# A change to a kernel

A Trainium2 kernel in Tile. Each change is traced through the code before it is run; then its result is given, and at the end why.

## The inputs

From the reference program:

~~~python
D_MODEL = 1024
BATCH = 1
SEQ = 1024
DEPTH = 1
CHUNK = 64
EPS = 1e-6
SSD_WIDTH = D_MODEL
SSD_HEAD_DIM = 64
SSD_HEADS = SSD_WIDTH // SSD_HEAD_DIM
SSD_GROUPS = 2
SSD_STATE = 128
SSD_CONV = 4
SSD_XBC = SSD_WIDTH + 2 * SSD_GROUPS * SSD_STATE
SC_WIDTH = D_MODEL
SC_GROUPS = 16
SC_CONV = 3
MIX_WIDTH = SSD_WIDTH + SC_WIDTH
IN_SIZES = (SSD_WIDTH, SSD_XBC, SSD_HEADS, SC_WIDTH, SC_WIDTH, SC_WIDTH)
IN_COLS = SSD_WIDTH + SSD_XBC + SSD_HEADS + 3 * SC_WIDTH
FFN_HIDDEN = 2816
FFN_CONV = 3
DT_MIN = 0.001
DT_MAX = 0.1
kernel_name = "hybrid_ssd_shortconv_adaln_block"
_first_inputs = setup_inputs
_narrow_inputs = setup_inputs
~~~

The reference program's inputs, by name, type and shape:

~~~text
x: float32 [1, 1024, 1024]
c: float32 [1, 1024]
w_ada: float32 [1, 1024, 6144]
b_ada: float32 [1, 6144]
norm1_w: float32 [1, 1024]
w_in: float32 [1, 1024, 5648]
ssd_conv_w: float32 [1, 4, 1536]
ssd_conv_b: float32 [1, 1536]
dt_bias: float32 [1, 16]
a_log: float32 [1, 16]
d_skip: float32 [1, 16]
ssd_norm_w: float32 [1, 1024]
sc_conv_w: float32 [1, 3, 1024]
sc_norm_w: float32 [1, 1024]
w_out: float32 [1, 2048, 1024]
norm2_w: float32 [1, 1024]
w_up: float32 [1, 1024, 5632]
ffn_conv_w: float32 [1, 3, 5632]
ffn_conv_b: float32 [1, 5632]
w_down: float32 [1, 2816, 1024]
final_norm_w: float32 [1024]
~~~

## The kernel

This version passes the check below. Parts that the changes do not touch are left out, as marked.

~~~python
from contextlib import ExitStack
import numpy as np
import concourse.bass as bass
import concourse.tile as tile
from concourse import mybir
from concourse._compat import with_exitstack
F32 = mybir.dt.float32
F32R = mybir.dt.float32r
I32 = mybir.dt.int32
AF = mybir.ActivationFunctionType
ALU = mybir.AluOpType
P = 128
T = 1024
D = 1024
ND = D // P
NT = T // P
NH = 16
HD = 64
NF = 22
EPS = 1e-6
CH = NT * NH
V_N1, V_CW, V_CB, V_SW, V_SN, V_YN, V_N2 = 0, 8, 56, 68, 92, 100, 108
V_FW, V_FB, V_C, V_BA = 116, 248, 292, 300
NV = 348
C_ID, C_CC, C_IN, C_SU, C_ON, C_SEL, C_SI = 0, 128, 256, 384, 512, 640, 672
NC = 688
@with_exitstack
def block_kernel(ctx: ExitStack, tc: tile.TileContext, x, crow, w_adat, w_m, w_z, w_dt,
                 w_out, w_up, w_down, vecs, rows, fnw, consts, out):
    nc = tc.nc
    PSUM = bass.MemoryType.PSUM
    left, right = "left", "right"
    pc = ctx.enter_context(tc.tile_pool(name="pc", bufs=1, side=left))
    ph = tc.alloc_tile_pool(name="ph", bufs=32, side=left)
    pw = tc.alloc_tile_pool(name="pw", bufs=4, side=left)
    pt = tc.alloc_tile_pool(name="pt", bufs=4, side=left)
    psm = ctx.enter_context(tc.tile_pool(name="psm", bufs=2, side=right))
    pd = ctx.enter_context(tc.tile_pool(name="pd", bufs=1, space=bass.MemoryType.DRAM))
    pg = ctx.enter_context(tc.tile_pool(name="pg", bufs=2, space=PSUM))
    ps = ctx.enter_context(tc.tile_pool(name="ps", bufs=4, space=PSUM))
    uid = [0]
    def nm(s):
        uid[0] += 1
        return f"{s}{uid[0]}"
    def big():
        return pg.tile([P, T], F32, tag="pg", name=nm("pg"))
    def bank():
        return ps.tile([P, 512], F32, tag="ps", name=nm("ps"))
    def hhalf(dt=F32R):
        return ph.tile([P, 512], dt, tag="H", name=nm("H"))
    def hpage():
        return hhalf(), hhalf()
    def small(dt=F32):
        return psm.tile([P, 512], dt, tag="sm", name=nm("sm"))
    def tpage(dt=F32):
        return pt.tile([P, T], dt, tag="T", name=nm("T"))
    def halves(page):
        return page[:, 0:512], page[:, 512:]
    def rawpage():
        return pw.tile([P, 1024], F32, tag="raw", bufs=3, name=nm("raw"))
    vec = pc.tile([P, NV], F32, name="vec")
    cst = pc.tile([P, NC], F32, name="cst")
    rw = pc.tile([P, 3, NH], F32, name="rw")
    ident = cst[:, C_ID:C_ID + P]
    ones = cst[:, C_ON:C_ON + P]
    def col(i):
        return vec[:, i:i + 1]
    def rsqrt(src, n, inv, space=None):
        def t_():
            return space.pop() if space else pc.tile([P, n], F32, tag=f"rs{n}", bufs=8,
                                                     name=nm("rs"))
# ... lines 72 to 86 left out
        return y
    def split(hi, lo, src, scale=None, eng=None):
        if scale is None:
            nc.scalar.activation(hi, src, AF.Copy)
            (eng or nc.vector).tensor_tensor(lo, src, hi.bitcast(F32), op=ALU.subtract)
        else:
            nc.scalar.activation(hi, src, AF.Copy, scale=scale)
            nc.vector.scalar_tensor_tensor(lo, src, scale, hi.bitcast(F32), op0=ALU.mult,
                                           op1=ALU.subtract)
    def mm3(o, ah, al, bh, bl, start, stop):
        nc.tensor.matmul(o, ah, bh, start=start, stop=False)
        nc.tensor.matmul(o, ah, bl, start=False, stop=False)
        nc.tensor.matmul(o, al, bh, start=False, stop=stop)
    def gemm_ct(w, hT, lT):
        o = big()
        wh = w[0].rearrange("p (k c) -> p k c", c=P)
        wl = w[1].rearrange("p (k c) -> p k c", c=P)
        for hf in range(2):
            s = slice(hf * 512, hf * 512 + 512)
            for k in range(ND):
                mm3(o[:, s], wh[:, k, :], wl[:, k, :], hT[k][hf], lT[k][hf],
                    k == 0, k == ND - 1)
        return o
    def load_w(src, fold=None, pool=None):
        raw = rawpage()
        nc.sync.dma_start(raw, src)
        if fold is not None:
            r2 = raw.rearrange("p (k c) -> p k c", c=512)
            nc.vector.tensor_tensor(r2, r2, fold.unsqueeze(1).to_broadcast([P, 2, 512]),
                                    op=ALU.mult)
        pool = pool or pw
        h = pool.tile([P, 1024], F32R, tag="wh", bufs=None if pool is pw else 2, name=nm("wh"))
        l = pool.tile([P, 1024], F32R, tag="wl", bufs=None if pool is pw else 2, name=nm("wl"))
        split(h, l, raw)
        return h, l
    def crow_in(t):
        nc.sync.dma_start(t, crow.partition_broadcast(P))
        nc.scalar.activation(t, t, AF.Silu)
        return t
    def mod_tile(name):
        return pc.tile([P, ND], F32, name=name)
    def mod_sum(t, sec, k, cr, raw=None):
        raw = rawpage() if raw is None else raw
        nc.sync.dma_start(raw, w_adat[sec * ND + k])
        nc.vector.scalar_tensor_tensor(raw, raw, 1.0, cr, op0=ALU.mult, op1=ALU.mult,
                                       accum_out=t[:, k:k + 1])
    def mod_shift(t, k, n, sec):
        b = V_BA + sec * ND + k
        nc.vector.tensor_tensor(t[:, k:k + n], t[:, k:k + n], vec[:, b:b + n], op=ALU.add)
    def mod_scale(t, k, n, sec, nv):
        mod_shift(t, k, n, sec)
        nc.vector.scalar_tensor_tensor(t[:, k:k + n], t[:, k:k + n], 1.0,
                                       vec[:, nv + k:nv + k + n], op0=ALU.add, op1=ALU.mult)
    def gate_out(t, sec):
        mod_shift(t, 0, ND, sec)
        o = bank()
        nc.tensor.transpose(o[:ND, 0:P], t, ident)
        gt = pc.tile([ND, P], F32, tag="gt", name=nm("gt"))
        nc.scalar.activation(gt, o[:ND, 0:P], AF.Copy)
        gd = pd.tile([D], F32, name=nm("gd"))
        nc.sync.dma_start(gd.rearrange("(k p) -> k p", p=P), gt)
        return gd
    px = tc.alloc_tile_pool(name="px", bufs=1, side=right)
    X = px.tile([P, NT, D], F32, name="X")
    a1 = tc.alloc_tile_pool(name="a1", bufs=1, side=left)
    ssq = pc.tile([P, NT], F32, name="ssq")
    A1c, sh1 = mod_tile("A1c"), mod_tile("sh1")
    b1p = mod_tile("b1p")
    def bcpage():
        return a1.tile([P, T], F32, tag="BC", bufs=4, name=nm("bc"))
    def mod1(k):
        mod_sum(A1c, 1, k, cr, bcpage())
        nc.vector.tensor_scalar(A1c[:, k:k + 1], A1c[:, k:k + 1], b1p[:, k:k + 1], col(V_N1 + k),
                                op0=ALU.add, op1=ALU.mult)
        mod_sum(sh1, 0, k, cr, bcpage())
        nc.gpsimd.tensor_tensor(sh1[:, k:k + 1], sh1[:, k:k + 1], col(V_BA + k), op=ALU.add)
    def xload(q):
        for c in range(q * 4, q * 4 + 4):
            nc.sync.dma_start(X[:, c, :], x[c * P:(c + 1) * P, :])
    def xnorm(q):
        for c in range(q * 4, q * 4 + 4):
            junk = a1.tile([P, D], F32, tag="seg", bufs=2, name=nm("junk"))
# ... lines 169 to 183 left out
    nc.sync.dma_start(vec, vecs)
    nc.gpsimd.tensor_scalar(b1p, vec[:, V_BA + ND:V_BA + 2 * ND], 1.0, None, op0=ALU.add)
    xnorm(0)
    mod1(0)
# ... lines 188 to 195 left out
    def gpart(j, k, q):
        s = slice(q * 512, q * 512 + 512)
        ks = slice(k * P, (k + 1) * P)
        mm3(g8[j][:, s], w8[j][0][:, ks], w8[j][1][:, ks], hT[k][q], lT[k][q],
            k == 0, k == ND - 1)
    for k in range(ND):
# ... lines 202 to 204 left out
        for q in range(2):
            s = slice(q * 512, q * 512 + 512)
            o = bank()
            for i in range(4):
                nc.tensor.transpose(o[:, i * P:(i + 1) * P],
# ... lines 210 to 214 left out
        if k == 0:
# ... lines 216 to 218 left out
            wdr = a1.tile([P, ND, NH], F32, tag="cb", bufs=2, name="wdr")
# ... lines 220 to 222 left out
    for k in range(ND):
        for q in range(2):
            gpart(1, k, q)
    odt = [bank(), bank()]
    for k in range(ND):
        for q in range(2):
# ... lines 229 to 233 left out
    px = tc.alloc_tile_pool(name="px2", bufs=4, side=right, reuse_waits="tile")
    def xquarter(dt=F32):
        return px.tile([P, 4, 512], dt, tag="xq", name=nm("xq"))
    xq = [[xquarter(), xquarter()] for g in range(2)]
    def xv(c, g):
        return xq[g][c // 4][:, c % 4, :]
    dts = a1.tile([2 * NH, T], F32, tag="seg", bufs=2, name="dts")
    for hf in range(2):
        nc.vector.tensor_copy(dts[:, hf * 512:hf * 512 + 512], odt[hf][:2 * NH, :])
    o = bank()
    for c in range(NT):
        nc.tensor.matmul(o[:, c * NH:(c + 1) * NH], dts[:, c * P:(c + 1) * P],
                         cst[:2 * NH, C_SI:C_SI + NH], start=True, stop=True)
    def sm(name):
        return pc.tile([P, CH], F32, name=name)
    def hb(a):
        return a.unsqueeze(1).to_broadcast([P, NT, NH])
    def v3(a):
        return a.rearrange("p (c h) -> p c h", h=NH)
    dt, ccv, Ein, Dec, Cd = sm("dt"), sm("ccv"), sm("Ein"), sm("Dec"), sm("Cd")
    aneg = pc.tile([P, NH], F32, name="aneg")
# ... lines 255 to 272 left out
    nc.vector.tensor_tensor(v3(ac), v3(dt), hb(aneg), op=ALU.mult)
    o = bank()
    for i, cc in enumerate((C_CC, C_IN, C_SU, C_ON)):
        nc.tensor.matmul(o[:, i * P:(i + 1) * P], cst[:, cc:cc + P], ac, start=True, stop=True)
    nc.vector.tensor_copy(ccv, o[:, 0:P])
    ncv = sm("ncv")
    nc.vector.tensor_scalar(ncv, o[:, 0:P], -1.0, None, op0=ALU.mult)
    for i, d in ((1, Ein), (2, Dec), (3, Cd)):
        nc.scalar.activation(d, o[:, i * P:(i + 1) * P], AF.Exp)
    o = bank()
    nc.tensor.transpose(o[:, 0:P], ccv, ident)
    nc.scalar.activation(ccT, o[:, 0:P], AF.Copy)
    ccd = pd.tile([CH * P], F32, name="ccd")
    nc.sync.dma_start(ccd.rearrange("(p t) -> p t", t=P), ccT)
    B = [None, None]
    Cm = [None, None]
    def to_time(t, j):
        for q in range(2):
            o = bank()
            for i in range(4):
                c = q * 4 + i
                nc.tensor.transpose(o[:, i * P:(i + 1) * P], t[:, c * P:(c + 1) * P], ident)
            nc.scalar.activation(xq[j // 4][q][:, :, j % 4 * P:(j % 4 + 1) * P],
                                 o.rearrange("p (c d) -> p c d", d=P), AF.Copy)
    late = []
    def flush():
        while late:
            late.pop(0)()
# ... lines 301 to 317 left out
    NQ = NF // 2
    tdn = [[pd.tile([P, T], F32, name=f"tdn{i}{q}") for q in range(2)] for i in range(NQ)]
    def sub(o, i0, i1, eng=None):
        (eng or nc.vector).tensor_tensor(o, i0, i1, op=ALU.subtract)
    def combine(i, src, dst, pages):
        pages0 = pages
        if i % 2 == 0 or pages:
            pages = pages or [a1.tile([P, T], F32, tag="seg", bufs=2, name=nm("cmb")) for q in range(2)]
            (a, c), (b, d) = [halves(t) for t in pages]
            io = [(t, slice(0, T), q) for q, t in enumerate(pages)]
        else:
            a, b, c = [a1.tile([P, 512], F32, tag="st", bufs=3, name=nm("cmb")) for q in range(3)]
            d = a1.tile([P, 512], F32, tag="xd", bufs=1, name=nm("cmb"))
            io = [(t, slice(h * 512, h * 512 + 512), q) for t, h, q in
                  ((a, 0, 0), (b, 0, 1), (d, 1, 1), (c, 1, 0))]
        for t, s, q in io:
            nc.sync.dma_start(t, src[q][:, s])
        eng = nc.gpsimd if pages0 else None
        sub(a, b, a, eng)
        sub(b, d, b)
        sub(d, d, a, eng)
        sub(c, c, d)
        for t, s, q in io:
            nc.sync.dma_start(dst[q][:, s], t)
    tout = [[pd.tile([P, T], F32, name=f"tout{i}{q}") for q in range(2)] for i in range(8)]
    cmb = list(range(NQ + 8))
    tmv = [[pd.tile([P, T], F32, name=f"tmv{k}{q}") for q in range(2)] for k in range(4)]
    def whole(o, k, q):
        nc.vector.tensor_tensor(o, hT[k][q].bitcast(F32), lT[k][q].bitcast(F32), op=ALU.add)
    def combine_h(k):
        a, b = halves(tpage())
        c, d = small(), small()
        whole(a, k, 1)
# ... lines 351 to 359 left out
    def combine_w(i, pages=None):
        w, t = (w_out, tout[i]) if i < 8 else (w_down, tdn[i - 8])
        m = i if i < 8 else i - 8
        combine(i, [w[0, m], w[1, m]], t, pages)
    g1, g2 = mod_tile("g1"), mod_tile("g2")
    NCMB = (1, 1, 2, 1, 2, 1, 2, 1, 2, 1)
    for n, j in enumerate((10, 11, 0, 1, 2, 3, 4, 5, 6, 7)):
        g = gemm_ct(load_w(w_m[j]), hT, lT)
        flush()
        xbc(j, g)
        for i in [cmb.pop(0) for _ in range(NCMB[n])]:
            combine_w(i)
        if n in (1, 3, 5, 7):
            combine_h(n // 2)
    state = [None, None]
    def ssd(c, g):
        cs = slice(c * P, (c + 1) * P)
        xg = xv(c, g)
        i0 = c * NH + g * 8
        seg = a1.tile([P, 8, P], F32, tag="seg", bufs=2, name=nm("seg"))
        nc.sync.dma_start(seg.rearrange("p h t -> p (h t)"),
                          ccd[i0 * P:(i0 + 8) * P].partition_broadcast(P))
        nc.vector.tensor_tensor(seg, seg, ccv[:, i0:i0 + 8].unsqueeze(2).to_broadcast([P, 8, P]),
                                op=ALU.min)
        for h in range(8):
            nc.scalar.activation(seg[:, h, :], seg[:, h, :], AF.Exp,
                                 bias=ncv[:, i0 + h:i0 + h + 1])
        o = bank()
        nc.tensor.matmul(o[:, 0:P], B[g][:, cs], Cm[g][:, cs], start=True, stop=True)
        nc.tensor.transpose(o[:, P:2 * P], B[g][:, cs], ident)
        cb = a1.tile([P, P], F32, tag="cb", bufs=2, name=nm("cb"))
        nc.vector.tensor_tensor(cb, o[:, 0:P], cst[:, C_IN:C_IN + P], op=ALU.mult)
        bt = a1.tile([P, P], F32, tag="bt", bufs=2, name=nm("bt"))
        nc.scalar.activation(bt, o[:, P:2 * P], AF.Copy)
        nc.vector.tensor_tensor(seg, seg, cb.unsqueeze(1).to_broadcast([P, 8, P]),
                                op=ALU.mult)
        def hv(a):
            return a.rearrange("p (h d) -> p h d", d=HD)
        def hc(a):
            return a[:, i0:i0 + 8].unsqueeze(2).to_broadcast([P, 8, HD])
        xd = a1.tile([P, 512], F32, tag="xd", bufs=1, name=nm("xd"))
        nc.vector.tensor_tensor(hv(xd), hv(xg), hc(dt), op=ALU.mult)
        y = bank()
        for h in range(8):
            nc.tensor.matmul(y[:, h * HD:(h + 1) * HD], seg[:, h, :],
                             xd[:, h * HD:(h + 1) * HD], start=True, stop=True)
        nc.gpsimd.tensor_tensor(hv(xg), hv(xg),
                                rw[:, 2, g * 8:g * 8 + 8].unsqueeze(2).to_broadcast(
                                    [P, 8, HD]), op=ALU.mult)
        nc.vector.tensor_tensor(xg, y, xg, op=ALU.add)
        if c > 0:
            yo = bank()
            nc.tensor.matmul(yo, Cm[g][:, cs], state[g], start=True, stop=True)
            tp = small()
            nc.vector.tensor_tensor(hv(tp), hv(yo), hc(Ein), op=ALU.mult)
            nc.vector.tensor_tensor(xg, xg, tp, op=ALU.add)
        if c < NT - 1:
            dx = small()
            nc.gpsimd.tensor_tensor(hv(dx), hv(xd), hc(Dec), op=ALU.mult)
            so = bank()
            nc.tensor.matmul(so, bt, dx, start=True, stop=True)
            ns = a1.tile([P, 512], F32, tag="st", bufs=3, name=nm("st"))
            if c == 0:
                nc.scalar.activation(ns, so, AF.Copy)
            else:
                nc.gpsimd.tensor_tensor(hv(ns), hv(state[g]), hc(Cd), op=ALU.mult)
                nc.vector.tensor_tensor(ns, so, ns, op=ALU.add)
            state[g] = ns
    flush()
    npage = [0]
    cur = [None]
    pv = [None]
    wts = {}
    def w_half():
        if cur[0] is None:
            n = npage[0]
            npage[0] += 1
            pool, nb = (pv[0], 1) if pv[0] and n % 5 == 4 else (pw, None)
            h, l = [pool.tile([P, 1024], F32R, tag=t, bufs=nb, name=nm(t)) for t in ("wh", "wl")]
            cur[0] = (h[:, 512:], l[:, 512:])
            return h[:, 0:512], l[:, 0:512]
        r, cur[0] = cur[0], None
        return r
    def prep(p, srcs, s3_tile, two, sums, early=None):
        rg, rv = rawpage(), rawpage()
        W = wts[p] = {}
        nc.sync.dma_start(rg, srcs[0])
        nc.sync.dma_start(rv, srcs[1])
        a11, a12 = halves(rg)
        a21, a22 = halves(rv)
        s3 = []
        def sp(name, src, eng=early):
            def f():
                W[name] = w_half()
                split(W[name][0], W[name][1], src if src is not None else s3[0], eng=eng)
            return f
        def sub3():
            s3.append(s3_tile())
            sums.tensor_tensor(s3[0], a11, a21, op=ALU.subtract)
        def tt(o, i0, i1, op):
            return lambda: sums.tensor_tensor(o, i0, i1, op=op)
        first = [sp("A11", a11, None)] + ([sp("A12", a12, None)] if two else [])
        rest = [sub3, tt(a21, a21, a22, ALU.add), tt(a11, a21, a11, ALU.subtract),
                sp("S2", a11), sp("S1", a21), sp("S3", None)]
        if not two:
            rest.append(sp("A12", a12))
        rest += [sp("A22", a22), tt(a12, a12, a11, ALU.subtract), sp("S4", a12)]
        if p == ("s", 0):
            rest[5:] = rest[7:] + rest[5:7]
        return first + rest
    spairs = []
    for j in range(0, 8, 2):
        spairs += [(20 + j, 28 + j), (21 + j, 29 + j), (12 + j, 13 + j)]
    NS = len(spairs)
    def prep_s(p):
        return prep(("s", p), [w_m[i] for i in spairs[p]],
                    lambda: psc[0].tile([P, 512], F32, tag="t3", bufs=1, name=nm("s3")), p < 2,
                    nc.gpsimd if p > 3 else nc.vector)
    psc = [None]
    grow = pc.tile([P, D], F32, name="grow")
    yss = pc.tile([P, 2 * NT], F32, name="yss")
    A2c, sh2 = mod_tile("A2c"), mod_tile("sh2")
    ysd = [pd.tile([P, T], F32, name=f"ysd{j}") for j in range(8)]
    OPS = {n: [None] * 4 for n in ("B11", "B21", "T1", "T2", "T3", "T4", "B22")}
    def load_grow(gd):
        nc.sync.dma_start(grow, gd.partition_broadcast(P))
    def ssd_norm(g):
        r = rsqrt(yss[:, g * NT:(g + 1) * NT], NT, 1.0 / 512)
        for c in range(NT):
            nc.vector.tensor_scalar(xv(c, g), xv(c, g), r[:, c:c + 1], None, op0=ALU.mult)
    def ssd_tile(j, t):
        g, js = j // 4, slice(j % 4 * P, (j % 4 + 1) * P)
        for q in range(2):
            o = bank()
            for i in range(4):
                nc.tensor.transpose(o[:, i * P:(i + 1) * P], xv(q * 4 + i, g)[:, js], ident)
            nc.scalar.activation(t[:, q * 512:q * 512 + 512], o, AF.Copy, scale=col(V_YN + j))
        nc.sync.dma_start(ysd[j], t)
    def pair_ops(k, raw, h, l):
        nc.sync.dma_start(raw, tmv[k][0])
        split(h, l, raw)
        for i, n in enumerate(("T2", "T1")):
            OPS[n][k] = h[:, i * 512:i * 512 + 512], l[:, i * 512:i * 512 + 512]
    def quarter_pages():
        t = xquarter(F32R).rearrange("p a b -> p (a b)")
        return t[:, 0:T], t[:, T:]
    for g in range(2):
        wz = [load_w(w_z[g, i]) for i in range(4)]
        for tg in range(4):
            for i in range(2):
                ssd(tg * 2 + i, g)
            os_ = halves(big())
            for k in range(ND):
                wh = wz[k // 2][0][:, (k % 2) * 512:(k % 2) * 512 + 512]
                wl = wz[k // 2][1][:, (k % 2) * 512:(k % 2) * 512 + 512]
# ... lines 515 to 525 left out
            if g == 1:
                if tg == 0:
                    ssd_norm(0)
                if tg in (1, 2):
                    for j in (2 * tg - 2, 2 * tg - 1):
                        ssd_tile(j, rawpage())
            if cmb and tg < 3:
                combine_w(cmb.pop(0), [rawpage(), rawpage()])
            if g == 0 and tg < 2:
                pair_ops(3 * tg, rawpage(), tpage(F32R), tpage(F32R))
            if g == 1 and tg == 2:
                pair_ops(1, rawpage(), *quarter_pages())
                pair_ops(2, rawpage(), *quarter_pages())
                w0 = prep_s(0)
    a1.release()
    psc[0] = tc.alloc_tile_pool(name="psc", bufs=1, side=left, reuse_waits="tile")
    def sc_page(tag, bufs):
        return psc[0].tile([P, T], F32, tag=tag, bufs=bufs, name=nm(tag))
    def add(o, i0, i1):
        nc.vector.tensor_tensor(o, i0, i1, op=ALU.add)
    def prod(o, wname, bname, p, start, stop, ks=range(4)):
        w, b_ = wts[p][wname], OPS[bname]
        for k in ks:
            s = slice(k * P, (k + 1) * P)
            mm3(o, w[0][:, s], w[1][:, s], b_[k][0], b_[k][1], start and k == 0,
                stop and k == 3)
    def prod_to(wname, bname, p):
        o = bank()
        prod(o, wname, bname, p, True, True)
        return o
    nxt = []
    def take(n):
        for _ in range(min(n, len(nxt))):
            nxt.pop(0)()
    for k in range(4):
        OPS["B11"][k] = hT[k][0], lT[k][0]
        OPS["B21"][k] = hT[k + 4][0], lT[k + 4][0]
        OPS["B22"][k] = hT[k + 4][1], lT[k + 4][1]
    std = pd.tile([16, T], F32, name="std")
    rd = pd.tile([16, T], F32, name="rd")
    sel = pc.tile([P, 32], F32R, name="sel")
    nc.vector.tensor_copy(sel, cst[:, C_SEL:C_SEL + 32])
    yd = [pd.tile([P, T], F32, name=f"yd{j}") for j in range(8)]
    def stats(j, q, tile):
        s = slice(q * 512, q * 512 + 512)
        t = []
        def squares():
            sq = psc[0].tile([P, 512], F32, tag="sq", bufs=3, name=nm("sq"))
            nc.scalar.activation(sq, acs[j][:, s], AF.Square)
            t.extend([sq, tile(F32R), tile(F32R)])
            split(t[1], t[2], sq)
        def sums():
            o = bank()
            nc.tensor.matmul(o[:32, :], sel, t[1], start=True, stop=False)
            nc.tensor.matmul(o[:32, :], sel, t[2], start=False, stop=True)
            d = t[0] if tile is small else tile(F32)
            nc.scalar.activation(d[:2, :], o[:2, :], AF.Copy)
            nc.scalar.dma_start(std[2 * j:2 * j + 2, s], d[:2, :])
        return squares, sums
    stq = []
    def stat():
        if stq and stq[0][0] is None:
            stq.pop(0)[1]()
        if stq:
            f = stq[0]
            f[0]()
            stq[0] = (None, f[1])
    def sc_stats(j0, j1, pg_):
        n = (j1 - j0) * 16
        st, *space = [pg_[:n, i * P:(i + 1) * P] for i in range(4)]
        nc.sync.dma_start(st, std[2 * j0:2 * j1].rearrange("g (c t) -> (g c) t", t=P))
        r = rsqrt(st, P, 1.0 / 64, space)
        nc.sync.dma_start(rd[2 * j0:2 * j1].rearrange("g (c t) -> (g c) t", t=P), r)
    def uts(tag):
        return psc[0].tile([P, 512], F32, tag=tag, bufs=1, name=nm(tag))
    acs = {}
    def pair_s(p, g, v):
# ... lines 603 to 612 left out
        for i, f in enumerate((g, v)):
            j = p // 3 * 2 + i
            nc.vector.tensor_tensor(acs[j], f, acs[j], op=ALU.mult)
            nc.sync.dma_start(yd[j], acs[j])
            stq.extend([stats(j, q, small if p < NS - 1 else hhalf) for q in range(2)])
    for tag, n, w in (("ac", 3, T), ("v", 1, T), ("u", 1, 512), ("t3", 1, 512), ("u2", 1, 512),
                      ("u3", 1, 512)):
        psc[0].tile([P, w], F32, tag=tag, bufs=n, name=nm("r"))
    k0, k1 = ("s", 0), ("s", 1)
    with tc.high_priority(offset=100):
        for f in w0:
            f()
        p1 = prod_to("A11", "B11", k0)
        u = uts("u")
        nc.scalar.activation(u, p1, AF.Copy)
        p2 = prod_to("A12", "B21", k0)
        gs = big()
        add(gs[:, 0:512], p2, u)
        p6 = prod_to("S2", "T2", k0)
        u2, u3 = uts("u2"), uts("u3")
# ... lines 633 to 637 left out
        raw = sc_page("ac", 3)
# ... lines 639 to 651 left out
    add(gs[:, 512:], p3, u3)
    nxt = prep_s(1)
    take(2)
    p1 = prod_to("A11", "B11", k1)
    u = uts("u")
    nc.scalar.activation(u, p1, AF.Copy)
    p2 = prod_to("A12", "B21", k1)
    gs1 = big()
    add(gs1[:, 0:512], p2, u)
    for j, t in enumerate(tpages):
        ssd_tile(4 + j, t)
    take(4)
    for k, raw in ((0, traw[2]), (1, traw[3])):
# ... lines 665 to 679 left out
    def mod_half(t, sec, k):
        if k == 0:
            hs[0] = pc.tile([P, 2, ND], F32, tag="hs", bufs=2, name=nm("hs"))
        for q in range(2):
            s, w = slice(q * 512, q * 512 + 512), small()
            nc.sync.dma_start(w, w_adat[sec * ND + k][:, s])
            nc.vector.scalar_tensor_tensor(w, w, 1.0, cr[:, s], op0=ALU.mult, op1=ALU.mult,
                                           accum_out=hs[0][:, q, k:k + 1])
        if k == ND - 1:
            add(t, hs[0][:, 0, :], hs[0][:, 1, :])
    for p in range(1, NS):
        k0 = ("s", p)
        nxt = prep_s(p + 1) if p + 1 < NS else []
        g_, v_ = gs, v
        gs = big() if p > 1 else gs1
        if p > 1:
            p1 = prod_to("A11", "B11", k0)
        pair_s(p - 1, g_, v_)
        if p > 1:
# ... lines 699 to 718 left out
        if p > 1:
            p2 = prod_to("A12", "B21", k0)
            add(gs[:, 0:512], p2, u)
        stat()
        take(2)
# ... lines 724 to 736 left out
        if p == NS - 2:
            sc_stats(0, 6, rawpage())
    pair_s(NS - 1, gs, v)
    mod_scale(A2c, 0, ND, 4, V_N2)
    mod_shift(sh2, 0, ND, 3)
    Y = [None] * 16
    pys = [None]
    def yhalf(dt=F32):
        return pys[0].tile([P, 512], dt, tag="ys", name=nm("ys"))
    for j in range(8):
        Y[j] = [hhalf(F32), hhalf(F32)]
    def ssd_load(q):
        for j in range(8):
            nc.sync.dma_start(Y[j][q], ysd[j][:, q * 512:q * 512 + 512])
    ssd_load(0)
    for f in stq:
        f[0]()
    psc[0].release()
    pys[0] = tc.alloc_tile_pool(name="pys", bufs=16, side=left, reuse_waits="tile")
    for j in range(8):
        Y[8 + j] = [yhalf(), yhalf()]
    def sc_pair(i, q):
        rt, s = halves(tpage()), slice(q * 512, q * 512 + 512)
        for h in range(2):
            j = 2 * i + h
            y = Y[8 + j][q]
            nc.sync.dma_start(y, yd[j][:, s])
            for g in range(2):
                nc.sync.dma_start(rt[h][g * 64:(g + 1) * 64, :],
                                  rd[2 * j + g, s].partition_broadcast(64))
            nc.vector.scalar_tensor_tensor(y, y, col(V_SN + j), rt[h], op0=ALU.mult, op1=ALU.mult)
    def sw_operands(Y, load, eng=None):
        def m1(i):
            return Y(i)[0], load(i, 0, 0), []
        def m2(i):
            gl, gr, vl, vr = Y(i)
            return vl, load(i, 0, 1), [lambda: sub(gl, gl, gr, eng), lambda: add(gr, gr, vr)]
        def m5(i):
            gl, gr, vl, vr = Y(i)
            return gr, load(i, 2, 0), [lambda: sub(gr, vr, gl)]
        def m6(i):
            gl, gr, vl, vr = Y(i)
            return gr, load(i, 3, 1), [lambda: sub(vl, vl, gr, eng)]
        def m3(i):
            return Y(i)[2], load(i, 1, 1), []
        def m7(i):
            return Y(i)[0], load(i, 3, 0), []
        def m4(i):
            return Y(i)[3], load(i, 2, 1), []
        return m1, m2, m5, m6, m3, m7, m4
    def acc_banks():
        return list(halves(big())) + [bank(), bank()]
    def operand(f, i, ring, eng=None):
        h, l = ring()
        a, w, after = f(i)
        split(h[:, 0:512], l[:, 0:512], a)
        split(h[:, 512:], l[:, 512:], w, eng=eng)
        for g in after:
            g()
        return h[:, 0:512], l[:, 0:512], h[:, 512:], l[:, 512:]
    def dmm(o, c, op, start, stop):
        ah, al, bh, bl = op
        cs = slice(c * P, (c + 1) * P)
        mm3(o, ah[:, cs], al[:, cs], bh, bl, start, stop)
    later = []
    def defer(n):
        for _ in range(min(n, len(later))):
            later.pop(0)()
    def product(f, n, ring, o=None, i0=0, i1=None, pops=1, eng=None):
        o = o or acc_banks()
        for i in range(i0, n if i1 is None else i1):
            op = operand(f, i, ring, eng)
            for c in range(4):
                dmm(o[c], c, op, i == 0, i == n - 1)
            defer(pops)
        return o
    nring = [0]
    wq = [None]
    def ring_o():
        n = nring[0]
        nring[0] += 1
        if n % 3 == 0:
            return tpage(F32R), tpage(F32R)
        return [pw.tile([P, T], F32R, tag=t, name=nm(t)) for t in ("wh", "wl")]
    NM2 = 3
    quarters = [(i, 0, 0) for i in range(7)] + [(i, 0, 1) for i in range(NM2)] + [(7, 0, 0)]
    quarters += [(i, 0, 1) for i in range(NM2, 8)]
    for page, half in ((2, 0), (3, 1), (1, 1), (3, 0), (2, 1)):
        quarters += [(i, page, half) for i in range(8)]
    ahead = []
    def fetch():
        if not quarters:
            return
        i, page, half = quarters.pop(0)
        if wq[0] is None:
            t, wq[0] = halves(rawpage())
        else:
            t, wq[0] = wq[0], None
        src = w_out[page, i] if page < 2 else tout[i][page - 2]
        nc.sync.dma_start(t, src[:, half * 512:half * 512 + 512])
        ahead.append(t)
    def load_o(i, page, half):
        fetch()
        return ahead.pop(0)
    def Yo(i):
        return Y[2 * i] + Y[2 * i + 1]
    m1, m2, m5, m6, m3, m7, m4 = sw_operands(Yo, load_o)
    def gate(t, c, hf):
        s = slice(hf * 512, hf * 512 + 512)
        nc.vector.tensor_tensor(t, t, grow[:, s], op=ALU.mult)
        add(xa[c][:, s], xa[c][:, s], t)
    def hset():
        return [hhalf(F32) for c in range(4)]
    for j, f in enumerate(stq):
        later += [f[1]] + [lambda j=j: sc_pair(j, 0)] * (j < 3)
    for _ in range(4):
        fetch()
    later += [lambda: ssd_load(1), lambda: sc_stats(6, 8, pgs)]
    pgs = hhalf(F32)
    o = product(m1, 8, ring_o, i1=7, pops=2, eng=nc.gpsimd)
    later += [lambda: sc_pair(3, 0)] + [lambda i=i: sc_pair(i, 1) for i in range(4)]
    o2 = product(m2, 8, ring_o, i1=NM2, eng=nc.gpsimd)
    op = operand(m1, 7, ring_o)
    for c in range(4):
        dmm(o[c], c, op, False, True)
    px.release()
    pxa = tc.alloc_tile_pool(name="pxa", bufs=1, side=right, reuse_waits="tile")
    xa = [pxa.tile([P, D], F32, name=f"xa{c}") for c in range(NT)]
    later += [lambda c=c: nc.sync.dma_start(xa[c], x[c * P:(c + 1) * P, :]) for c in range(NT)]
    acc = hset()
    for c in range(4):
        nc.scalar.activation(acc[c], o[c], AF.Copy)
    o = product(m2, 8, ring_o, o2, NM2, eng=nc.gpsimd)
    c11 = hset()
    for c in range(4):
        add(c11[c], o[c], acc[c])
    later += [lambda: None] * 2 + [lambda c=c: gate(c11[c], c, 0) for c in range(4)]
    o = product(m5, 8, ring_o)
    u4 = hset()
    for c in range(4):
        nc.scalar.activation(u4[c], o[c], AF.Copy)
    o = product(m6, 8, ring_o)
    for c in range(4):
        add(acc[c], o[c], acc[c])
        add(u4[c], u4[c], acc[c])
    o = product(m3, 8, ring_o)
    c12 = hset()
    for c in range(4):
        add(c12[c], o[c], u4[c])
    x2d = [pd.tile([P, D], F32, name=f"x2d{c}") for c in range(NT)]
    def x_norm(c):
        nc.sync.dma_start(x2d[c], xa[c])
        sq = pc.tile([P, 2], F32, tag="sq1", bufs=4, name=nm("sq1"))
        junk = small()
        for hf in range(2):
            nc.scalar.activation(junk, xa[c][:, hf * 512:hf * 512 + 512], AF.Square,
                                 accum_out=sq[:, hf:hf + 1])
        nc.vector.tensor_tensor(sq[:, 0:1], sq[:, 0:1], sq[:, 1:2], op=ALU.add)
        r = rsqrt(sq[:, 0:1], 1, 1.0 / D)
        xn[c] = xa[0] if c == NT - 1 else xa[c]
        if c < NT - 1:
            nc.scalar.activation(xn[c], xa[c], AF.Copy, scale=r)
        else:
            nc.scalar.activation(xn[c][:, 0:512], xa[c][:, 0:512], AF.Copy, scale=r)
            nc.vector.tensor_scalar(xn[c][:, 512:], xa[c][:, 512:], r, None, op0=ALU.mult)
    def f_tile(q, k):
        o = bank()
        for i in range(4):
            nc.tensor.transpose(o[:, i * P:(i + 1) * P], xn[4 * q + i][:, k * P:(k + 1) * P], ident)
        f = yhalf()
        nc.scalar.activation(f, o, AF.Identity, scale=A2c[:, k:k + 1], bias=sh2[:, k:k + 1])
        return f
    xn = [None] * NT
    f0, f1 = [None] * ND, [None] * ND
    def half0(k):
        f0[k] = f_tile(0, k)
        o = OPS["B11" if k < 4 else "B21"]
        o[k % 4] = hpage()
        split(o[k % 4][0], o[k % 4][1], f0[k])
    for c in range(4):
        later += [lambda c=c: gate(c12[c], c, 1), lambda c=c: x_norm(c)]
    o = product(m7, 8, ring_o)
    for c in range(4):
        add(acc[c], o[c], acc[c])
        add(u4[c], o[c], u4[c])
    later += [lambda k=k: half0(k) for k in range(8)]
    for c in range(4):
        later += [lambda c=c: gate(u4[c], c + 4, 1), lambda c=c: gate(acc[c], c + 4, 0)]
    NL = 4
    o4 = product(m4, 8, ring_o, i1=8 - NL, pops=3)
    ops = [operand(m4, i, ring_o) for i in range(8 - NL, 8)]
    defer(len(later))
    npage[0] = 0
    def prep_u(p):
        def s3_tile():
            if p == 0:
                return s3_first
            return pv[0].tile([P, 512], F32, tag="t3", bufs=1, name=nm("s3"))
        return prep(p, [w_up[2 * p], w_up[2 * p + 1]], s3_tile, p < 2,
                    nc.gpsimd if p > 1 else nc.vector, nc.gpsimd if p == 0 else None)
    w0 = prep_u(0)
    u_first, s3_first = halves(rawpage())
    for f in w0[:5]:
        f()
    w0 = w0[5:]
    for c in range(4):
        for i in range(NL):
            dmm(o4[c], c, ops[i], False, i == NL - 1)
        t = hhalf(F32)
        nc.vector.tensor_tensor(t, o4[c], grow[:, 0:512], op=ALU.mult)
        add(xa[c + 4][:, 0:512], xa[c + 4][:, 0:512], t)
        with tc.high_priority(offset=60):
            x_norm(c + 4)
    load_grow(gd2)
    nput = [0]
    def f1_tiles(k):
        f1[k] = f_tile(1, k)
        f1[k + 4] = f_tile(1, k + 4)
    def put(name, k, src, eng=None):
        n = nput[0]
        nput[0] += 1
        if n < 8:
            d = hpage()
        elif n < 12:
            d = halves(tpage(F32R))
        elif n == 15:
            d = small(F32R), small(F32R)
        else:
            d = yhalf(F32R), yhalf(F32R)
        OPS[name][k] = d
        split(d[0], d[1], src, eng=eng)
    for f in w0:
        f()
    p6, p5 = halves(big())
    G = {0: big()}
    p7 = G[0][:, 0:512]
    p1 = bank()
    prod(p1, "A11", "B11", 0, True, True)
    nc.scalar.activation(u_first, p1, AF.Copy)
    f1_tiles(0)
    f1_tiles(1)
    p2 = bank()
    prod(p2, "A12", "B21", 0, True, True)
    f1_tiles(2)
    f1_tiles(3)
    pxa.release()
    for k in range(4):
        t3 = small()
        with tc.high_priority(offset=60):
            sub(f0[k], f1[k], f0[k])
            sub(t3, f1[k + 4], f1[k])
            sub(f1[k], f1[k + 4], f0[k])
            put("T2", k, f1[k])
            put("T1", k, f0[k])
            put("T3", k, t3)
        prod(p6, "S2", "T2", 0, True, True, [k])
        prod(p5, "S1", "T1", 0, True, True, [k])
        prod(p7, "S3", "T3", 0, True, True, [k])
    for k in range(4):
        sub(f0[k + 4], f0[k + 4], f1[k], nc.gpsimd)
        put("T4", k, f0[k + 4], nc.gpsimd)
        put("B22", k, f1[k + 4], nc.gpsimd)
    pv[0] = tc.alloc_tile_pool(name="pv", bufs=1, side=right, reuse_waits="tile")
    hd = [pd.tile([P, T], F32, name=f"hd{p}") for p in range(NF - 1)]
    def utile(tag):
        return pv[0].tile([P, 512], F32, tag=tag, bufs=1, name=nm(tag))
    cv = {}
    def conv_in(g, j):
        t = pv[0].tile([P, T], F32, tag="cv", bufs=3, name=nm("cv"))
        nc.scalar.activation(t, g, AF.Identity, scale=col(V_FW + 88 + j), bias=col(V_FB + j))
        return t
    def conv_taps(t, g, j):
        for i in (1, 2):
            nc.vector.scalar_tensor_tensor(t[:, i:], g[:, :T - i], col(V_FW + (2 - i) * 44 + j),
                                           t[:, i:], op0=ALU.mult, op1=ALU.add)
    def gate_end(p):
        g = G[p]
        cv[p, 0] = conv_in(g, p)
        take(2)
        conv_taps(cv[p, 0], g, p)
        nc.scalar.activation(cv[p, 0], cv[p, 0], AF.Silu)
    def pair_end(p):
        last = p == NF - 1
        o = hp_tile(p) if last else cv[p, 1]
        nc.vector.tensor_tensor(o, cv[p, 0], cv[p, 1], op=ALU.mult)
        if not last:
            nc.sync.dma_start(hd[p], o)
    def prod1(p):
        p1 = bank()
        prod(p1, "A11", "B11", p, True, True)
        return p1
    def copy1(p1):
        u = utile("u")
        nc.scalar.activation(u, p1, AF.Copy)
        return u
    def prod2(p):
        p2 = bank()
        prod(p2, "A12", "B21", p, True, True)
        return p2
    early_ops = []
    def early_operand(i):
        def load():
            raw = rawpage()
            nc.sync.dma_start(raw[:, 0:512], hd[2 * i][:, 0:512])
            nc.sync.dma_start(raw[:, 512:], w_down[0, i, :, 0:512])
            early_ops.append([raw])
        def sp(j):
            def f():
                h, l = w_half()
                split(h, l, early_ops[i][0][:, j * 512:j * 512 + 512])
                early_ops[i] += [h, l]
            return f
        load()
        return [sp(0), sp(1)]
    u = u_first
    for p in range(NF):
        nxt = prep_u(p + 1) if p + 1 < NF else sum(map(early_operand, range(3)), [])
        if p:
            G[p] = big()
            if p > 1:
                p1 = prod1(p)
            gate_end(p - 1)
            if p > 1:
                u = copy1(p1)
            p6 = bank()
            prod(p6, "S2", "T2", p, True, True)
        u2, u3 = utile("u2"), utile("u3")
        add(u2, p6, u)
        take(3)
        if p:
            pair_end(p - 1)
            take(1)
            p5, p7 = bank(), bank()
            prod(p5, "S1", "T1", p, True, True)
            prod(p7, "S3", "T3", p, True, True)
        v = pv[0].tile([P, T], F32, tag="v", bufs=1, name=nm("v"))
        add(u3, p7, u2)
        add(v[:, 512:], p5, u3)
        add(u2, p5, u2)
        take(2)
        if p > 1:
            p2 = prod2(p)
        add(G[p][:, 0:512], p2, u)
        if p == 0:
            u, p2 = copy1(prod1(1)), prod2(1)
        p4 = bank()
        prod(p4, "A22", "T4", p, True, True)
        add(v[:, 0:512], p4, u3)
        cv[p, 1] = conv_in(v, NF + p)
        take(2)
        conv_taps(cv[p, 1], v, NF + p)
        p3 = bank()
        prod(p3, "S4", "B22", p, True, True)
        add(G[p][:, 512:], p3, u2)
        take(20)
    NE = len(early_ops)
    o = acc_banks()
    for i in range(NE):
        for c in range(4):
            dmm(o[c], c, early_ops[i][1:], i == 0, False)
    pys[0].release()
    pt.release()
    pw.release()
    ph.release()
    pl = ctx.enter_context(tc.tile_pool(name="pl", bufs=1, side=left, reuse_waits="tile"))
    def load_d(i, page, half):
        if first:
            return first.pop()
        t = pl.tile([P, 512], F32, tag="wr", bufs=6, name=nm("wr"))
        src = w_down[page, i] if page < 2 else tdn[i][page - 2]
        nc.sync.dma_start(t, src[:, half * 512:half * 512 + 512])
        return t
    def ring():
        return [pl.tile([P, T], F32R, tag="ring", bufs=12, name=nm("rg")) for i in range(2)]
    hp = {}
    def hp_tile(k):
        hp[k] = pl.tile([P, T], F32, name=f"hp{k}")
        return hp[k]
    def load_hid(k):
        if k < NF - 1:
            nc.sync.dma_start(hp_tile(k), hd[k])
    def L(k):
        return hp[k][:, 0:512]
    def R(k):
        return hp[k][:, 512:]
    first = []
    first.append(load_d(NE, 0, 0))
    acc = [pl.tile([P, 512], F32, name=f"acc{c}") for c in range(4)]
    def Yd(i):
        for k in (2 * i, 2 * i + 1):
            if k not in hp:
                load_hid(k)
        return L(2 * i), R(2 * i), L(2 * i + 1), R(2 * i + 1)
    m1, m2, m5, m6, m3, m7, m4 = sw_operands(Yd, load_d)
    def m1(i):
        load_hid(2 * i)
        return L(2 * i), load_d(i, 0, 0), []
    def gate_t4(i):
        def f():
            t = R(2 * i)
            nc.sync.dma_start(t, tdn[i][0][:, 512:])
            nc.vector.tensor_tensor(t, t, grow[:, 0:512], op=ALU.mult)
        return f
    def m4(i):
        return R(2 * i + 1), R(2 * i), []
    later += [lambda: None] * 4 + [lambda: gate_end(NF - 1), lambda: pair_end(NF - 1)]
    o = product(m1, NQ, ring, o, NE)
    for c in range(4):
        nc.scalar.activation(acc[c], o[c], AF.Copy)
    pv[0].release()
    pr_ = ctx.enter_context(tc.tile_pool(name="pr", bufs=1, side=right, reuse_waits="tile"))
    o = product(m2, NQ, ring)
    def xtile(c, hf):
        t = pr_.tile([P, 512], F32, tag="xt", bufs=2, name=nm("xt"))
        nc.sync.dma_start(t, x2d[c][:, hf * 512:hf * 512 + 512])
        return t
    sq = pc.tile([P, 2, NT], F32, name="sqf")
    def gated(t, c, hf):
        xt = xtile(c, hf)
        nc.vector.tensor_tensor(t, t, grow[:, hf * 512:hf * 512 + 512], op=ALU.mult)
        nc.vector.tensor_tensor(t, t, xt, op=ALU.add)
    def squared(t, c, hf, junk=None):
        junk = small() if junk is None else junk
        nc.scalar.activation(junk, t, AF.Square, accum_out=sq[:, hf, c:c + 1])
        nc.vector.tensor_tensor(t, t, fw[:, hf * 512:hf * 512 + 512], op=ALU.mult)
    res = {}
    def finish(n0, n1):
        n = n1 - n0
        r = pc.tile([P, n], F32, tag=f"rf{n}", bufs=2, name=nm("rf"))
# ... lines 1166 to 1178 left out
    fw = pr_.tile([P, D], F32, name="fw")
    nc.sync.dma_start(fw, fnw.partition_broadcast(P))
    for c in range(4):
        res[c, 0] = pr_.tile([P, 512], F32, name=f"y{c}")
        add(res[c, 0], o[c], acc[c])
    def rest(c):
        def f():
            xt, t = xtile(c + 4, 0), acc[c]
            nc.vector.tensor_tensor(t, t, grow[:, 0:512], op=ALU.mult)
            add(t, t, xt)
        return f
    def done(c, hf):
        def f():
            gated(res[c, hf], c, hf)
            squared(res[c, hf], c, hf)
        return f
    def fin(n0, n1):
        return lambda: finish(n0, n1)
    later += [lambda: None] * 3 + [done(c, 0) for c in range(4)]
    o = product(m5, NQ, ring)
    u4 = [pr_.tile([P, 512], F32, name=f"u4{c}") for c in range(4)]
    for c in range(4):
        nc.scalar.activation(u4[c], o[c], AF.Copy)
    o = product(m6, NQ, ring)
    for c in range(4):
        add(acc[c], o[c], acc[c])
        add(u4[c], u4[c], acc[c])
    later += [gate_t4(i) for i in range(NQ)]
    o = product(m3, NQ, ring)
    for c in range(4):
        t = res[c, 1] = pr_.tile([P, 512], F32, name=f"z{c}")
        add(t, o[c], u4[c])
    later += [done(0, 1), done(1, 1), fin(0, 2), done(2, 1), done(3, 1), fin(2, 4)]
    o = product(m7, NQ, ring)
    for c in range(4):
        add(acc[c], o[c], acc[c])
# ... lines 1215 to 1217 left out
    NL = 5
    o = product(m4, NQ, ring, i1=NQ - NL)
    ops = [operand(m4, i, ring) for i in range(NQ - NL, NQ)]
    defer(len(later))
# ... lines 1222 to 1245 left out
def _cols(a):
    return np.ascontiguousarray(a.reshape(-1, P).T)
def _stationary(w):
    k, n = w.shape
    return np.ascontiguousarray(
        w.reshape(k // P, P, n // P, P).transpose(2, 1, 0, 3).reshape(n // P, P, k))
def _moving(w):
    k, n = w.shape
    return np.ascontiguousarray(
        w.reshape(k // 256, 2, P, 2, 512).transpose(3, 0, 2, 1, 4).reshape(2, k // 256, P, 1024))
def kernel(**inputs):
# ... lines 1257 to 1262 left out
    NFH = w_up.shape[1] // 2
    up = _stationary(w_up)
    arrays = {
# ... lines 1266 to 1271 left out
        "w_out": _moving(a["w_out"][0]),
        "w_up": np.stack([up[:NF], up[NF:]], axis=1).reshape(2 * NF, P, 1024),
        "w_down": _moving(a["w_down"][0]),
        "vecs": np.concatenate(
# ... lines 1276 to 1284 left out
    args = {
        k: nc.dram_tensor("in_" + k, v.shape, mybir.dt.from_np(v.dtype), kind="ExternalInput").ap()
        for k, v in arrays.items()
    }
    out = nc.dram_tensor("out_0", (T, D), F32, kind="ExternalOutput").ap()
# ... lines 1290 to 1294 left out
~~~

## The check

Each version is built for the chip and then run in the instruction-level simulator with its race detector on. The run must end, and the outputs must be finite and agree with the reference within bounds. A version can fail by a data race, a semaphore race, a deadlock, NaN or inf, wrong values, a read of memory that it has not written, or a refusal by the build. The simulator fills memory that was never written with NaN and refuses most reads of bytes that still belong to an earlier tile. Tile gives a tile its slot at its first write; tiles of one tag take their slots in the order in which the code first writes them, while other ready work may be reordered; a deadlock over slots is found when the kernel is built.

## Change 1, to the kernel above

~~~diff
--- before.py
+++ after.py
@@ -434,7 +434,7 @@
         if cur[0] is None:
             n = npage[0]
             npage[0] += 1
-            pool, nb = (pv[0], 1) if pv[0] and n % 5 == 4 else (pw, None)
+            pool, nb = (pv[0], 1) if pv[0] and n % 5 == 0 else (pw, None)
             h, l = [pool.tile([P, 1024], F32R, tag=t, bufs=nb, name=nm(t)) for t in ("wh", "wl")]
             cur[0] = (h[:, 512:], l[:, 512:])
             return h[:, 0:512], l[:, 0:512]
@@ -815,7 +815,7 @@
     def ring_o():
         n = nring[0]
         nring[0] += 1
-        if n % 3 == 0:
+        if n == 0 or n > 15 and n % 3 == 0:
             return tpage(F32R), tpage(F32R)
         return [pw.tile([P, T], F32R, tag=t, name=nm(t)) for t in ("wh", "wl")]
     NM2 = 3
@@ -871,7 +871,7 @@
     for c in range(4):
         add(c11[c], o[c], acc[c])
     later += [lambda: None] * 2 + [lambda c=c: gate(c11[c], c, 0) for c in range(4)]
-    o = product(m5, 8, ring_o)
+    o = product(m5, 8, ring_o, eng=nc.gpsimd)
     u4 = hset()
     for c in range(4):
         nc.scalar.activation(u4[c], o[c], AF.Copy)
@@ -935,7 +935,7 @@
         return prep(p, [w_up[2 * p], w_up[2 * p + 1]], s3_tile, p < 2,
                     nc.gpsimd if p > 1 else nc.vector, nc.gpsimd if p == 0 else None)
     w0 = prep_u(0)
-    u_first, s3_first = halves(rawpage())
+    u_first, s3_first = [hhalf(F32) for i in range(2)]
     for f in w0[:5]:
         f()
     w0 = w0[5:]
@@ -967,6 +967,7 @@
         split(d[0], d[1], src, eng=eng)
     for f in w0:
         f()
+    w1 = prep_u(1)
     p6, p5 = halves(big())
     G = {0: big()}
     p7 = G[0][:, 0:512]
@@ -977,6 +978,12 @@
     f1_tiles(1)
     p2 = bank()
     prod(p2, "A12", "B21", 0, True, True)
+    for f in w1[:2]:
+        f()
+    p1n = bank()
+    prod(p1n, "A11", "B11", 1, True, True)
+    p2n = bank()
+    prod(p2n, "A12", "B21", 1, True, True)
     f1_tiles(2)
     f1_tiles(3)
     pxa.release()
@@ -1050,7 +1057,7 @@
         return [sp(0), sp(1)]
     u = u_first
     for p in range(NF):
-        nxt = prep_u(p + 1) if p + 1 < NF else sum(map(early_operand, range(3)), [])
+        nxt = w1[2:] if p == 0 else prep_u(p + 1) if p + 1 < NF else sum(map(early_operand, range(3)), [])
         if p:
             G[p] = big()
             if p > 1:
@@ -1078,7 +1085,7 @@
             p2 = prod2(p)
         add(G[p][:, 0:512], p2, u)
         if p == 0:
-            u, p2 = copy1(prod1(1)), prod2(1)
+            u, p2 = copy1(p1n), p2n
         p4 = bank()
         prod(p4, "A22", "T4", p, True, True)
         add(v[:, 0:512], p4, u3)
~~~

### Trace

1. The hunks in order.
- `w_half`: the page taken from `pv[0]` (tags "wh"/"wl", bufs 1) moves from `n % 5 == 4` to `n % 5 == 0`; the others come from `pw` (4 slots a tag).
- `ring_o`: fewer pages from `pt` tag "T", more from `pw` "wh"/"wl".
- `product(m5, ...)` gets `eng=nc.gpsimd` for the weight-side subtract.
- `u_first, s3_first` move from a "raw" page to two "H" tiles of `ph`.
- `w1 = prep_u(1)` is called early: two "raw" tiles (bufs 3) and two DMAs.
- `w1[:2]`, `p1n`, `p2n`: one more weight page and two `bank()` tiles (tag "ps", 4 slots) before `f1_tiles(2)`.
- At p == 0 `nxt` is `w1[2:]`, and `u, p2` come from `p1n`, `p2n`.

2. `ring_o`. Calls in order: n = 0..6 for m1, 7..9 for m2, 10 for `operand(m1, 7)`, 11..15 for m2, 16..23 m5, 24..31 m6, 32..39 m3, 40..47 m7, 48..51 m4, 52..55 `ops`. Each operand up to 51 is read by `dmm` directly after its splits, so its slot returns. For n > 15 the rule is the old one. Of the held `ops`, n = 54 goes to "T", and 52, 53, 55 hold three "wh" slots. Page 0 of `prep_u(0)` takes the fourth through `w0[:5]` (A11, A12, then three sums). Page 1 is written after the `dmm(o4[c], c, ops[i], ...)` loop frees the three. No cycle here.

3. `eng=nc.gpsimd` in m5 reaches `split(h[:, 512:], l[:, 512:], w, eng=eng)`. The operands `lo`, `w` and `hi` are SBUF tiles, so the ban on GpSimd touching PSUM is not met.

4. Pages in the up phase. `npage[0] = 0`. Pair 0 has seven halves: page 0 (A11, A12), page 1 (S2, S1), page 2 (S3, A22), page 3 first half (S4). `w1[:2]` puts A11 of pair 1 in the second half of page 3 and A12 in page 4. `pv[0]` is still None, so page 4 comes from `pw`. Page 0 is last read by `prod(p2, "A12", "B21", 0, ...)`, which stands before `w1[:2]`; page 4 takes its slot. Page 5 (second split of `w1[2:]`, after `pv[0]` exists) goes to `pv[0]`. This part holds.

5. "raw" slots. Pair 0 holds rg and rv until the splits in `w0` finish, all written before `w1 = prep_u(1)`. With `u_first` moved off "raw", pair 1's two loads find slots. `s3_first` is written by `sub3` in `w0[:5]` before its split; `u_first` is written by `nc.scalar.activation(u_first, p1, AF.Copy)` before `add(u2, p6, u)`. Both have a writer ahead of the reader.

6. "H" slots (32). After `half0` 16 halves are held for B11 and B21 throughout. `put` with n < 8 takes 16 more: n = 0..7 are T2, T1, T3 of k = 0 and 1, then T2, T1 of k = 2. All these stay live through the whole p loop, since every `prod` reads `OPS`. That is 32 of 32. Is there room for `u_first` and `s3_first`? `s3_first` is dead after its split in `w0`, so its slot returns. `u_first` is written right after `p1` and last read by `add(G[p][:, 0:512], p2, u)` at p == 0; its first read is `add(u2, p6, u)`.

7. Following `u_first`. With it live, 16 + 1 slots are taken, leaving 15 for the 16 halves of `put`. The 16th half is `d[1]` of `put("T1", 2, f0[2])` (n = 7). It needs a slot, and no B11, B21 or earlier `put` half is released before p = NF - 1. The only candidate is `u_first`. Its release needs `add(u2, p6, u)`, which reads `p6` after `prod(p6, "S2", "T2", 0, True, True, [k])` for k = 3, which needs `put("T2", 3, ...)` (n = 9, tag "T") and not T1. So `p6` alone can finish. The last read, `add(G[0][:, 0:512], p2, u)`, writes the bank half that is `p7 = G[0][:, 0:512]`, after `add(u3, p7, u2)` reads it; `p7` needs T3 for k = 2, 3 (n = 8, 11, tag "T"), again not T1. If the scheduler moves these past the blocked split and past `prod(p5, ...)` at k = 2, `u_first` could be freed. But `p5` and `p6` are halves of one tile in different banks, and `u2`, `u3` come from `pv[0]`, allocated after `pxa.release()`, which is reachable. `add(u2, p5, u2)` is not needed by the G add. The "H" count thus rests on reordering of ready work and is not certainly a cycle; it stays a second suspicion.

8. "ps" slots (4). Before `p1`, `o4[2]` and `o4[3]` are released by the gating loop. `p1` is freed by its copy. `p2` is held until `add(G[0][:, 0:512], p2, u)`. `p1n` is held until `copy1(p1n)` at p == 0, `p2n` until the G add at p == 1. That is three held, one free. `f1_tiles(2)` and `f1_tiles(3)` cycle through the one free bank, each released by its activation into `yhalf()`. Slow but it proceeds.

9. The loop at p == 0. `p5`, `p6`, `p7` are in `big()` tiles. The G add frees `p2`, `copy1` frees `p1n`; `p4`, `p3` then have banks beside `p2n`. At p == 1: `p6` is freed by `add(u2, p6, u)`, `p5` and `p7` plus `p2n` make three. No cycle on "ps".

10. "wh" slots in the loop. `pw` holds pages 1, 2, 3, 4. At p == 0 `take(3)` runs the sums; `take(2)` writes S2 of pair 1 into page 4's second half and S1 into page 5 (`pv`); the next `take(2)` writes S3 (page 5) and A22 (page 6, slot of page 1, read out by p6 and p5); `take(20)` writes S4 in page 6. At p == 1, pair 2 has six halves first-free: A11 and S2 on page 7, taken with pages 2 and (after p3 of pair 0 and `p1n`) 3 free. The pattern has the old phase shifted by one page, the `pv` page every fifth; page 10 waits for page 5, dead after pair 1. Step correction: pair 2 has seven halves, pages 7 to 10; page 10's first write (S4) comes at `take(20)` of p == 1, after p5 and p7 of pair 1. This closes.

11. Back to step 7, the full chain. The blocked instruction is the VectorE subtract writing `lo` of T1[2]. TensorE's `prod(p5, ..., [2])` waits on it, while `prod(p7, ..., [2])` and, of k = 3, `prod(p6, ..., [3])` and `prod(p7, ..., [3])` must go ahead. "H" has no later writer that is needed. `put("T3", 2)` and the puts of k = 3 use "T". `sub(f1[3], ...)` is independent. `add(u3, p7, u2)` reads `u2` before `add(u2, p5, u2)` rewrites it, so it is free to run. `copy1` is unaffected. Ready work may be reordered, so the scheduler can reach the G add, release `u_first`, and then write T1[2]. `pv[0]` reuses `pxa` bytes, whose readers `f1_tiles` come earlier. Interleaved groups are in separate banks, so `start` flags clear nothing foreign.

12. Weighing. No wrong index, illegal operand or unwritten read was found. The riskiest new access is the 33rd live "H" tile; it is closed only by `add(G[p][:, 0:512], p2, u)` not depending on T1, which lets the slot return. A deadlock at build is the fault to expect if other "H" tiles linger or the scheduler keeps order there. The forecast is a pass with modest confidence.

Verdict before the run: it passes the check (chance of passing: 57 in 100).

### Result

The version deadlocked.

~~~text
DeadlockException: Deadlock detected!
Tile H1271_7028 (needed by I-7030, InstTensorTensor from kernel.py::91) is waiting for a slot of tag 'H' of pool 'ph' (bufs=32); all of that tag's slots are held by H1142_6494, H1143_6495, H1146_6505, H1147_6506, H1150_6516, H1151_6517, H1156_6546, H1157_6547, H1160_6557, H1161_6558, H1164_6568, H1165_6569, H1171_6599, H1172_6600, H1175_6610, H1176_6611, H1189_6677, H1254_6973, H1255_6974, H1256_6977, H1257_6978, H1258_6981, H1259_6982, H1261_6998, H1262_6999, H1263_7002, H1264_7003, H1265_7006, H1266_7007, H1268_7023, H1269_7024, H1270_7027.
Tile pg1307_7190 (needed by I-7264, InstTensorTensor from kernel.py::545) is waiting for a slot of tag 'pg' of pool 'pg' (bufs=2); all of that tag's slots are held by pg1229_6851, pg1230_6852.
Tile ps1312_7202 (needed by I-7203, InstMatmult from kernel.py::97) is waiting for a slot of tag 'ps' of pool 'ps' (bufs=4); all of that tag's slots are held by ps1240_6895, ps1244_6927, ps1300_7145, ps1304_7169.
Tile raw1328_7305 (needed by I-7307, InstDMACopy from kernel.py::447) is waiting for a slot of tag 'raw' of pool 'pw' (bufs=3); all of that tag's slots are held by raw1305_7186, raw1306_7187, raw1327_7304.
Tile wh1315_7224 (needed by I-7258, InstActivation from kernel.py::90) is waiting for a slot of tag 'wh' of pool 'pw' (bufs=4); all of that tag's slots are held by wh1221_6830, wh1241_6910, wh1302_7163, wh1309_7193.
Tile wh1325_7300 (needed by I-7324, InstActivation from kernel.py::90) is waiting for a slot of tag 'wh' of pool 'pv' (bufs=1); all of that tag's slots are held by wh1297_7138.
If the tiles on a line above must be live at the same time, raise bufs= for their tag or give some of them another tag.
  line 1297, in kernel: with _tile.TileContext(nc) as tc:
~~~

## Trying a fix

Step 7 met this fault but trusted reordering to end it. H1142 to H1176 are B11/B21; H1189 is `u_first`; H1254 to H1270 are 15 `put` halves; H1271 is the low half of T1[2]. ps1240 is `p2`, still held: its add never ran. `u_first` must leave "H".

~~~diff
--- before.py
+++ after.py
@@ -936,5 +936,5 @@
                     nc.gpsimd if p > 1 else nc.vector, nc.gpsimd if p == 0 else None)
     w0 = prep_u(0)
-    u_first, s3_first = [hhalf(F32) for i in range(2)]
+    u_first, s3_first = halves(rawpage())
     for f in w0[:5]:
         f()
~~~

"H" then needs exactly 32 of 32 slots. "raw" holds three: the shared page and pair 0's two, which return after the `w0` splits, so `w1` loads pair 1 there; pair 2 waits for pair 1 and the page. With page 0 also first, page n waits for n - 5 from page 6 on. The remaining risk is "ps": `p2`, `p1n` and `p2n` leave one bank for `f1_tiles`, which drains through activations. A pass is likely. Chance of passing: 83 in 100.

The patched version passed the check.

The run confirms that moving `u_first` and `s3_first` off "H" removes the deadlock; it does not show which edge held the add back, and no chip ran it. The patch cures the fault and gives up only that move. "Step 7 met this fault but trusted reordering": the trust is step 11's. "page n waits for n - 5" is too strict: the message shows pages 1 and 6 held together.

## Why change 1 failed

The deciding rule comes from the message and the code: 33 tiles cannot be live in a tag with `bufs=32`. Before the change `u_first` sat in a "raw" page, so 32 fitted exactly. The message does not name the edge that closes the cycle. It may be the shared tile in `p6, p5 = halves(big())`: `p5` needs the missing half, and no other printed access ties the reads of `u` to T1.

On a chip. The build stops while the instructions are being ordered, so no program exists and nothing reaches a chip.

The trace in hindsight. Steps 6 and 7 counted correctly: 33 tiles for 32 slots, blocked at `d[1]` of `put("T1", 2, f0[2])`. Step 11 then dismissed it: "Ready work may be reordered, so the scheduler can reach the G add, release `u_first`, and then write T1[2]." Step 7 had said "So `p6` alone can finish", though it noted that "`p5` and `p6` are halves of one tile in different banks"; this takes a read of `p6` to be free of the unfinished writes to `p5`. No printed line grants that, so step 11 closed on unknown behaviour of the builder, and step 12's "closed only by" named the add but no line that shows it free of T1. Step 10 also gave page 6 the "slot of page 1", which by the naming order (wh1221, wh1302) was still held; this changes no count.

The printed code showed that `u_first` is released inside the p loop, after all of `put`, so in code order the tag overflows for certain, and the one way out starts with a read of `p6`. The other counts hold on a recount, and the patched version's pass showed no second fault.

To carry over. When a change moves a tile into a tag whose slots are already all needed, count the live tiles in code order. If the count exceeds `bufs` and the releasing read comes later in the code, do not count on reordering to free the slot unless that read, and everything it waits for, is shown not to wait on the blocked write. Otherwise treat a deadlock at build as likely.
